# A change to a kernel

A Trainium2 kernel in Tile. Each change is traced through the code before it is run; then its result is given, and at the end why.

## The inputs

From the reference program:

~~~python
D_MODEL = 1024
BATCH = 1
SEQ = 256
DEPTH = 1
HEAD_DIM = 128
MOBA_HEADS = 6
MOBA_BLOCK = 256
MOBA_TOPK = 3
MOBA_QCHUNK = 32
GMLP_GROUPS = 6
GMLP_GROUP_DIM = 128
GMLP_CHUNK = 128
XATTN_HEADS = 4
MEM_LEN = 256
ROPE_THETA = 500000.0
ROT_DIM = HEAD_DIM // 4
EPS = 1e-6
A_WIDTH = MOBA_HEADS * HEAD_DIM
B_WIDTH = GMLP_GROUPS * GMLP_GROUP_DIM
C_WIDTH = XATTN_HEADS * HEAD_DIM
IN_SPLITS = (A_WIDTH, A_WIDTH, A_WIDTH, A_WIDTH, B_WIDTH, B_WIDTH, B_WIDTH, C_WIDTH, C_WIDTH, D_MODEL, D_MODEL, D_MODEL)
IN_WIDTH = 4 * A_WIDTH + 3 * B_WIDTH + 2 * C_WIDTH + 3 * D_MODEL
kernel_name = "hybrid_moba_gmlp_xattn_gated_layer"
_drawn_inputs = setup_inputs
def setup_inputs(seed: int = 0) -> dict:
    key = jax.random.key(seed)
    ks = jax.random.split(key, 16)
    f32 = jnp.float32
    def nrm(k, shape, fan_in):
        return jax.random.normal(k, shape, f32) * (fan_in ** -0.5)
    def gain(k, shape):
        return 1.0 + 0.1 * jax.random.normal(k, shape, f32)
    return {
        "x": jax.random.normal(ks[0], (BATCH, SEQ, D_MODEL), f32),
        "mem": jax.random.normal(ks[1], (BATCH, MEM_LEN, D_MODEL), f32),
        "norm_g": gain(ks[2], (DEPTH, D_MODEL)),
        "mem_norm_g": gain(ks[3], (DEPTH, D_MODEL)),
        "final_norm_g": gain(ks[4], (D_MODEL,)),
        "w_in": nrm(ks[5], (DEPTH, D_MODEL, IN_WIDTH), D_MODEL),
        "w_mem_kv": nrm(ks[6], (DEPTH, D_MODEL, 2 * C_WIDTH), D_MODEL),
        "gmlp_ln_g": gain(ks[7], (DEPTH, B_WIDTH)),
        "w_spatial": nrm(ks[8], (DEPTH, GMLP_GROUPS, GMLP_CHUNK, GMLP_CHUNK), GMLP_CHUNK),
        "b_spatial": gain(ks[9], (DEPTH, GMLP_GROUPS, GMLP_CHUNK)),
        "w_branch_a": nrm(ks[10], (DEPTH, A_WIDTH, D_MODEL), A_WIDTH),
        "w_branch_b": nrm(ks[11], (DEPTH, B_WIDTH, D_MODEL), B_WIDTH),
        "w_branch_c": nrm(ks[12], (DEPTH, C_WIDTH, D_MODEL), C_WIDTH),
        "w_out": nrm(ks[13], (DEPTH, D_MODEL, D_MODEL), D_MODEL),
    }
def setup_inputs(seed=0):
    import zlib
    import numpy as np
    out = dict(_drawn_inputs(seed))
    spreads = {}
    factors = {'mem_norm_g': 8.0, 'gmlp_ln_g': 2.676, 'b_spatial': 4.25}
    for name, (base, spread) in spreads.items():
        noise = np.random.default_rng([zlib.crc32(name.encode()), seed]).standard_normal(out[name].shape)
        drawn = base * np.exp(spread * noise) if base else spread * noise
        out[name] = __import__('jax').numpy.asarray(drawn.astype(out[name].dtype))
    for name, factor in factors.items():
        out[name] = (out[name] * factor).astype(out[name].dtype)
    return out
~~~

## The kernel

This version passes the check below. Parts that the changes do not touch are left out, as marked.

~~~python
from contextlib import ExitStack
import numpy as np
import concourse.bass as bass
import concourse.tile as tile
from concourse import mybir
from concourse._compat import with_exitstack
from concourse.masks import make_identity
F32 = mybir.dt.float32
F32R = mybir.dt.float32r
BF16 = mybir.dt.bfloat16
AF = mybir.ActivationFunctionType
OP = mybir.AluOpType
AX = mybir.AxisListType
PSUM = bass.MemoryType.PSUM
D = 1024
S = 256
KD = D // 128
HA, GB, HC = 6, 6, 4
AW, BW, CW = 768, 768, 512
EPS = 1e-6
SCALE = 128 ** -0.5
NEG = -3.0e38
CH = 1024
PIECE = 2 * CH
NG = 2 * KD
class Clock:
    TABLES = (AF.Sqrt, AF.Exp, AF.Silu, AF.Sigmoid)
    def __init__(self):
        self.t = {"pe": 4.2, "dve": 3.6, "act": 3.6, "pool": 3.6}
        self.at, self.last, self.table = 0.0, None, AF.Sqrt
    def begin(self, ready=0.0):
        self.at, self.last = ready, None
    def step(self, eng, cost):
        hop = 0.0 if self.last in (None, eng) else 0.35 if self.last == "pe" else 0.08
        self.at = self.t[eng] = max(self.t[eng], self.at + hop) + cost
        self.last = eng
# ... lines 37 to 60 left out
    def __init__(self, real, eng, clock):
        self.real, self.eng, self.clock = real, eng, clock
    def __getattr__(self, op):
        real = getattr(self.real, op)
        if op in ("dma_start", "preload_act_table"):
            return real
        def call(out, *args, **kw):
            r = real(out, *args, **kw)
            self.clock.step(self.eng, self.clock.cost(self.eng, op, out, args, kw))
            return r
        return call
class Units:
    def __init__(self, clock, ahead):
        self.clock, self.ahead = clock, ahead
        self.todo, self.done, self.end = [], {}, {}
    def add(self, name, fn, after=(), cost=(0, 0, 0, 0), gap=0, before=(), first=False):
        engines = [e for e, x in zip(("pe", "dve", "act", "pool"), cost) if x] or ["none"]
        unit = (name, fn, tuple(after), engines, gap, tuple(before))
        self.todo.insert(0 if first else len(self.todo), unit)
    def mark(self, name, i, end=None):
        self.done[name] = i
        self.end[name] = self.clock.at if end is None else end
    def slot(self, i, pe):
        k, now = self.clock, self.clock.t["pe"]
        rest = []
# ... lines 86 to 119 left out
def tile_hybrid_layer(ctx: ExitStack, tc: tile.TileContext, xw, memT, mem, x, fin_g, ln_g, w, w_sp, b_sp, rope, out):
    nc = tc.nc
    clock = Clock()
    pe, act_, dve, pool = (Timed(e, n, clock) for e, n in
                           ((nc.tensor, "pe"), (nc.scalar, "act"), (nc.vector, "dve"), (nc.gpsimd, "pool")))
    ctx.enter_context(tc.manual_schedule())
    const = ctx.enter_context(tc.tile_pool(name="const", bufs=1))
    act = ctx.enter_context(tc.tile_pool(name="act", bufs=1))
    wts = ctx.enter_context(tc.tile_pool(name="wts", bufs=1))
    work = ctx.enter_context(tc.tile_pool(name="work", bufs=2))
    psum = ctx.enter_context(tc.tile_pool(name="psum", bufs=1, space=PSUM))
    V = {}
    def slot_tile(name, shape, tag, dt=F32):
        V[name] = act.tile(shape, dt, name=name, tag=tag)
        return V[name]
    def bank():
        return psum.tile([128, 512], F32, name="aux", tag="aux", bufs=4)
    def acc_bank():
        return psum.tile([128, 512], F32, name="acc", tag="acc", bufs=4)
    def tsl(t):
        return slice(t * 128, (t + 1) * 128)
    def hsl(h):
        return slice(h * 128, (h + 1) * 128)
    RAW, SPL, LEAD = 3, 4, 3
    raw, hi, lo = {}, {}, {}
    def raw_alloc(j):
        raw[j] = wts.tile([128, PIECE], F32, name="raw", tag="raw", bufs=RAW)
    def load_part(j, a, b):
        src = bass.AP(tensor=w.tensor, offset=w.offset + j * 128 * PIECE + a, ap=[[PIECE, 128], [1, b - a]])
        nc.sync.dma_start(raw[j][:, a:b], src)
    free = {}
    def load(j):
        free["d", j] = max(clock.t["pe"], free.get(("w", 2 * (j - RAW) + 1), 0.0)) + 5.0
        raw_alloc(j)
        load_part(j, 0, PIECE)
    def split_alloc(c):
        hi[c] = wts.tile([128, CH], F32R, name="hi", tag="hi", bufs=SPL)
        lo[c] = wts.tile([128, CH], F32R, name="lo", tag="lo", bufs=SPL)
    def split_hi(c, a=0, b=CH):
        o = (c % 2) * CH
        act_.activation(hi[c][:, a:b], raw[c // 2][:, o + a:o + b], AF.Copy)
    def split_lo(c, a=0, b=CH):
        o = (c % 2) * CH
        dve.tensor_tensor(lo[c][:, a:b], raw[c // 2][:, o + a:o + b], hi[c][:, a:b].bitcast(F32),
                                OP.subtract)
    def split(c, part):
        if part == "hi":
            clock.begin(max(free.get(c - SPL, 0.0), free["d", c // 2]))
            split_alloc(c)
            split_hi(c)
            free["h", c] = clock.at + 0.08
        else:
            clock.begin(free["h", c])
            split_lo(c)
            free["w", c] = clock.at + 0.08
    def split2(src, dh, dl):
        act_.activation(dh, src, AF.Copy)
        dve.tensor_tensor(dl, src, dh.bitcast(F32), OP.subtract)
    XW = S + 512
    st = [act.tile([128, NG + 4 * XW], F32, name="st0", tag="p1"), act.tile([128, 4 * XW], F32, name="st1", tag="p2")]
    gain = st[0][:, 0:NG]
    gains = const.tile([128, NG], F32, name="gains")
    def st_k(k, a, b):
        o = (NG if k < 4 else 0) + (k % 4) * XW
        return st[k // 4][:, o + a:o + b]
    def load_st(queue, k, a, b):
        o = 0 if k < 4 else -NG - 4 * XW
        row, at = (NG + XW, 0) if k == 0 else (XW, 128 * (NG + k * XW))
        a, b = (a and a + NG, b + NG) if k == 0 else (a, b)
        src = bass.AP(tensor=xw.tensor, offset=xw.offset + at + a, ap=[[row, 128], [1, b - a]])
        o += NG + k * XW if k else 0
        queue.dma_start(st[k // 4][:, o + a:o + b], src)
    def x_k(k):
        return st_k(k, 0, S)
# ... lines 194 to 204 left out
    V["xk"] = act.tile([128, 2, D], F32, name="xk", tag="xr")
    nc.sync.dma_start(V["xk"], x)
    warm = work.tile([128, 512], BF16, name="warm", tag="p", bufs=3)
    nc.vector.memset(warm, 0.0)
    ones = const.tile([128, 128], F32, name="ones")
    nc.vector.memset(ones, 1.0)
    eps = const.tile([128, 1], F32, name="eps")
    nc.vector.memset(eps, EPS)
    ident = const.tile([128, 128], F32, name="ident")
# ... lines 214 to 218 left out
    hh = act.tile([128, KD, S], F32R, name="hh", tag="hh")
    hl = act.tile([128, KD, S], F32R, name="hl", tag="hl")
    def sq_tile():
        return work.tile([128, S], F32, name="sq", tag="sq", bufs=2)
    rstd = const.tile([128, 2], F32, name="rstd")
    rstm = const.tile([128, 2], F32, name="rstm")
    ssx = const.tile([128, 2], F32, name="ssx")
    ssm = const.tile([128, 2], F32, name="ssm")
    bc = {}
    def row_squares(src, acc, junk):
        act_.activation(junk, src, AF.Square, accum_out=acc)
    def rms_rows(acc, dst):
        rt = work.tile([128, 2], F32, name="rt", tag="rt")
        act_.activation(rt, acc, AF.Sqrt, bias=eps, scale=1.0 / D)
        dve.reciprocal(dst, rt)
    def rms_diag(r, name):
        dg = work.tile([128, 2, 128], F32, name="dg", tag="sq", bufs=2)
        for t in range(2):
            dve.tensor_scalar(dg[:, t, :], ident, r[:, t:t + 1], None, op0=OP.mult)
        bc["d" + name] = dg
    def rms_bcast(name):
        p = bank()
        for t in range(2):
            pe.matmul(p[:, tsl(t)], ones, bc["d" + name][:, t, :], start=True, stop=True)
        bc[name] = work.tile([128, S], F32, name="bc", tag="ssq", bufs=2)
        act_.activation(bc[name], p[:, 0:S], AF.Copy)
    def gain_hi(src, g, dh):
        act_.activation(dh, src, AF.Copy, scale=g)
    def gain_lo(src, g, dh, dl):
        dve.scalar_tensor_tensor(dl, src, g, dh.bitcast(F32), op0=OP.mult, op1=OP.subtract)
    for c in range(4):
        split_alloc(c)
# ... lines 251 to 281 left out
            chunks += [("out", c, kh * 4), ("out", c, kh * 4 + 2)]
    n_all = len(chunks)
    n_pieces = n_all // 2
    acc = {}
    U = Units(clock, {"dve": 2.4, "act": 2.4, "pool": 6.0})
    now = [0]
    def mm3(p, s_hi, s_lo, m_hi, m_lo, first, last):
        pe.matmul(p, s_hi, m_hi, start=first, stop=False)
        pe.matmul(p, s_hi, m_lo, start=False, stop=False)
        pe.matmul(p, s_lo, m_hi, start=False, stop=last)
    def scaled_lo(dl, p, f, dh):
        dve.scalar_tensor_tensor(dl, p, f, dh.bitcast(F32), op0=OP.mult, op1=OP.subtract)
    def sub_lo(dl, p, dh):
        dve.tensor_tensor(dl, p, dh.bitcast(F32), OP.subtract)
    def later(name, fn, *args, cost=(0, 0.5, 0, 0), after=()):
        after = list(after) or [f"c{now[0]}"]
        U.add(name, lambda: fn(*args), cost=cost, after=after, first=True)
    def mm_tok(c):
        _, name, o, k0 = chunks[c]
        sh, sl = {"mv": ("mh", "ml"), "sig": ("nh", "nl")}.get(name, (None, None))
        sh, sl = (V[sh], V[sl]) if sh else (hh, hl)
# ... lines 303 to 334 left out
    def evict_v(o):
# ... lines 336 to 339 left out
        for t in range(2):
            p, f = acc["vvb", o][t], rstd[:, t:t + 1]
            n = max(0, min(512, AW - o))
            if n and t == 0:
                h, l = V["v0"][:, 0, o:o + n], V["v0"][:, 1, o:o + n]
                act_.activation(h, p[:, 0:n], AF.Copy, scale=f)
                later(f"v0l{o}", scaled_lo, l, p[:, 0:n], f, h)
            elif n:
                act_.activation(V["v1"][:, o:o + n], p[:, 0:n], AF.Copy, scale=f)
            if n < 512:
                act_.activation(V["vb"][:, t, o + n - AW:o + 512 - AW], p[:, n:512], AF.Copy, scale=f)
        U.mark(f"vvb.{o}", now[0])
    def mm_fea(c):
        _, name, h = chunks[c]
        sh, sl = (V["mh"], V["ml"]) if name == "mk" else (V["nh"], V["nl"])
        p = acc_bank()[:, 0:S]
        for k in range(KD):
            mm3(p, hi[c][:, hsl(k)], lo[c][:, hsl(k)], sh[:, k, :], sl[:, k, :], k == 0, k == KD - 1)
        if name in ("q", "k"):
            if name == "q" and h == 0:
                slot_tile("qk", [128, HA, 2, S], "p1")
            act_.activation(V["qk"][:, h, int(name == "k"), :], p, AF.Copy)
        elif name in ("qc", "mk"):
            if name == "qc" and h == 0:
                slot_tile("cx", [128, 3, HC, S], "p2", F32R)
                slot_tile("qcl", [128, HC, S], "och", F32R)
            if name == "mk" and h == 0:
                slot_tile("mkl", [128, HC, S], "ocl", F32R)
            if name == "qc":
                act_.activation(V["cx"][:, 0, h, :], p, AF.Copy)
                later(f"qcl{h}", sub_lo, V["qcl"][:, h, :], p, V["cx"][:, 0, h, :])
            else:
                tmp = sq_tile()
                dve.tensor_tensor(tmp, p, bc["m"], OP.mult)
                later(f"mkl{h}", sub_lo, V["mkl"][:, h, :], tmp, V["cx"][:, 1, h, :], after=[f"mkh{h}"])
                later(f"mkh{h}", lambda a, b: act_.activation(a, b, AF.Copy), V["cx"][:, 1, h, :], tmp,
                      cost=(0, 0, 0.35, 0))
        elif name == "ub":
            if h == 0:
                slot_tile("ub", [128, GB, S], "ub")
            act_.activation(V["ub"][:, h, :], p, AF.Copy)
        elif name in ("ga", "gc"):
            if h == 0:
                slot_tile(name, [128, HA if name == "ga" else HC, S], name)
            act_.activation(V[name][:, h, :], p, AF.Silu)
        elif name == "gb":
            g = sq_tile()
            act_.activation(g, p, AF.Silu)
            pool.tensor_tensor(V["ub"][:, h, :], V["ub"][:, h, :], g, OP.mult)
        U.mark(f"{name}{h}", now[0])
    mask = const.tile([128, 256], F32, name="mask")
    trig = const.tile([32, 2, S], F32, name="trig")
    wsp = const.tile([128, GB, 128], F32, name="wsp")
    bsb = const.tile([128, GB, 128], F32, name="bsb")
    def setup_consts():
        nc.sync.dma_start(trig, rope)
        nc.gpsimd.memset(mask, 0.0)
        nc.gpsimd.affine_select(out=mask[:, 128:256], in_=mask[:, 128:256], pattern=[[-1, 128]], base=0,
                                channel_multiplier=1, compare_op=OP.is_ge, fill=NEG)
    def rows(a, n):
        return bass.AP(tensor=a.tensor, offset=a.offset, ap=[[0, 128], [1, n]])
    def setup_gmlp():
        nc.sync.dma_start(wsp, w_sp)
        nc.sync.dma_start(bsb.rearrange("p g t -> p (g t)"), rows(b_sp, BW))
        slot_tile("lng", [128, BW], "lng")
        nc.sync.dma_start(V["lng"], rows(ln_g, BW))
        for g in range(GB):
            nc.gpsimd.affine_select(out=wsp[:, g, :], in_=wsp[:, g, :], pattern=[[1, 128]], base=0,
                                    channel_multiplier=-1, compare_op=OP.is_ge, fill=0.0)
    U.mark("xk", 4, 18.5)
    U.add("nxa", lambda: (slot_tile("nh", [128, KD, S], "nh", F32R), slot_tile("nl", [128, KD, S], "nl", F32R)))
    def x_squares():
        for t in range(2):
            row_squares(V["xk"][:, t, :], ssx[:, t:t + 1], act.tile([128, D], F32, name="jx", tag=("och", "ocl")[t]))
        rms_rows(ssx, rstd)
        rms_diag(rstd, "x")
    U.add("xrow", x_squares, after=["xk"], gap=1, cost=(0, 0, 1.9, 0))
    U.add("xrms", lambda: rms_bcast("x"), after=["xrow"], cost=(0.5, 0, 0.4, 0))
    for k in range(KD):
# ... lines 419 to 426 left out
    U.add("consts", setup_consts, after=["xrms"])
    def load_mem():
        for i in range(2):
            slot_tile(f"mt{i}", [128, KD // 2, S], f"mr{i}")
            nc.sync.dma_start(V[f"mt{i}"], memT[:, 4 * i:4 * i + 4, :])
        for t, g in enumerate(("och", "ocl")):
            slot_tile(f"mm{t}", [128, D], g)
            nc.sync.dma_start(V[f"mm{t}"], mem[:, t, :])
    def mem_alloc():
        slot_tile("mh", [128, KD, S], "hh", F32R)
        slot_tile("ml", [128, KD, S], "hl", F32R)
    def mem_k(k):
        return V[f"mt{k // 4}"][:, k % 4, :]
    U.add("load_mem", load_mem, after=["consts"])
# ... lines 441 to 443 left out
    U.add("mrow", lambda: (rms_rows(ssm, rstm), rms_diag(rstm, "m")), after=["msq0", "msq1"],
          cost=(0, 0.6, 0.3, 0))
    U.add("mrms", lambda: rms_bcast("m"), after=["mrow"], gap=2, cost=(0.5, 0, 0.4, 0))
    U.add("gmlp", setup_gmlp, after=["load_mem"], gap=4)
    def load_fin():
        slot_tile("fing", [128, D], "ga")
        nc.sync.dma_start(V["fing"], rows(fin_g, D))
    def rope_unit(h):
        q = V["qk"][0:32, h, :, :]
        sh = work.tile([32, 2, S], F32, name="rs", tag="pth", bufs=2)
        dve.stream_shuffle(sh.rearrange("p a s -> p (a s)"), q.rearrange("p a s -> p (a s)"),
                                 [(i + 16) % 32 for i in range(32)])
        co, si = (trig[:, i, None, :].to_broadcast([32, 2, S]) for i in range(2))
        dve.tensor_tensor(sh, sh, si, OP.mult)
        dve.tensor_tensor(q, q, co, OP.mult)
        dve.tensor_tensor(q, q, sh, OP.add)
    def transpose4(p, blocks):
        for j, src in enumerate(blocks):
            pe.transpose(p[:, hsl(j)], src, ident)
    ST = {}
    def softmax_max(kind, h, mx, srcs):
        nm = work.tile([128, 2], F32, name="nm", tag="nm", bufs=4)
        dve.tensor_scalar(nm, mx, -SCALE, None, op0=OP.mult)
        ST[kind + "m", h] = nm, srcs
    def softmax_exp(kind, h):
        nm, srcs = ST[kind + "m", h]
        sm = work.tile([128, 2], F32, name="sm", tag="sm", bufs=4)
        p = work.tile([128, 512], F32, name="p", tag="p", bufs=3)
        off = [0, srcs[0].shape[-1], srcs[0].shape[-1] + srcs[1].shape[-1]]
        for t in range(2):
            act_.activation(p[:, off[t]:off[t + 1]], srcs[t], AF.Exp, bias=nm[:, t:t + 1], scale=SCALE,
                                 accum_out=sm[:, t:t + 1])
        ST[kind, h] = p, sm, off
    def softmax_norm(kind, h):
        p, sm, off = ST[kind, h]
        rc = work.tile([128, 2], F32, name="rc", tag="rc", bufs=3)
        dve.reciprocal(rc, sm)
        for t in range(2):
            pt = p[:, off[t]:off[t + 1]]
            dve.tensor_scalar(pt, pt, rc[:, t:t + 1], None, op0=OP.mult)
    def a_split_hi(h):
        qk = V["qk"][:, h].rearrange("p a s -> p (a s)")[:, 128:512]
        qh, ql = (work.tile([128, 384], F32R, name=n, tag=n, bufs=2) for n in ("qh", "ql"))
        act_.activation(qh, qk, AF.Copy)
        ST["q", h] = (qk, qh, ql)
    def a_split_lo(h):
        qk, qh, ql = ST["q", h]
        sub_lo(ql, qk, qh)
    def a_scores(h):
        q = V["qk"][:, h]
        _, qh, ql = ST["q", h]
        ps = bank()
        pe.matmul(ps[:, 0:128], q[:, 0, 0:128], q[:, 1, 0:128], start=True, stop=True)
        mm3(ps[:, 128:384], qh[:, 0:128], ql[:, 0:128], qh[:, 128:384], ql[:, 128:384], True, True)
        sc = work.tile([128, 384], F32, name="sc", tag="sc", bufs=2)
        mx = work.tile([128, 2], F32, name="mx", tag="mx", bufs=3)
        for t, (a, b) in enumerate(((0, 128), (128, 384))):
            m = mask[:, 128:256] if t == 0 else mask
            dve.tensor_tensor_reduce(sc[:, a:b], ps[:, a:b], m, 1.0, NEG, OP.add, OP.max,
                                           mx[:, t:t + 1])
        softmax_max("a", h, mx, (sc[:, 0:128], sc[:, 128:384]))
    def p_tiles(kind, h, ps):
        pth, ptl = (work.tile([128, 512], F32R, name=n, tag=n, bufs=2) for n in ("pth", "ptl"))
        ST[kind + "T", h] = (ps, pth, ptl)
        return pth
    def p_lo(kind, h, n):
        ps, pth, ptl = ST[kind + "T", h]
        sub_lo(ptl[:, 0:n], ps[:, 0:n], pth[:, 0:n])
    def a_pT(h):
        p = ST["a", h][0]
        ps = bank()
        transpose4(ps, [p[:, hsl(j)] for j in range(3)])
        pth = p_tiles("a", h, ps)
        act_.activation(pth[:, 0:S], ps[:, 0:S], AF.Copy)
        ST["a1", h] = work.tile([128, 128], F32, name="pt1", tag="pt1", bufs=2)
        act_.activation(ST["a1", h], ps[:, S:S + 128], AF.Copy)
    def a_pv(h):
        _, pth, ptl = ST["aT", h]
        v0 = V["v0"]
        ps = bank()
        mm3(ps[:, 0:S], v0[:, 0, hsl(h)], v0[:, 1, hsl(h)], pth[:, 0:S], ptl[:, 0:S], True, False)
        pe.matmul(ps[:, 128:256], V["v1"][:, hsl(h)], ST["a1", h], start=False, stop=True)
        act_.activation(V["qk"][:, h, 0, :], ps[:, 0:S], AF.Copy)
    def back(stage, n):
        n -= 3 if stage == "p" else 2
        return [] if n < 0 else [f"a{stage}{n}" if n < HA else f"c{stage}{n - HA}"]
    lst = const.tile([128, 2, 2], F32, name="lst")
    lrs = const.tile([128, 2], F32, name="lrs")
    def ln_rstd():
        for t in range(2):
            st = work.tile([128, 2, 6], F32, name="bst", tag="bst")
            for i in range(2):
                dve.bn_stats(st[:, i, :], V["vb"][:, t, 384 * i:384 * (i + 1)])
            dve.bn_aggr(lst[:, t, :], st)
        rt = work.tile([128, 2], F32, name="rt", tag="rt")
        act_.activation(rt, lst[:, :, 1], AF.Sqrt, bias=eps, scale=1.0)
        dve.reciprocal(lrs, rt)
    def ln_apply(t):
        vb = V["vb"][:, t, :]
        dve.tensor_scalar(vb, vb, lst[:, t, 0:1], lrs[:, t:t + 1], op0=OP.subtract, op1=OP.mult)
        pool.tensor_tensor(vb, vb, V["lng"], OP.mult)
    U.add("lnr", ln_rstd, after=["vvb.1024"], cost=(0, 2.2, 0.2, 0))
    for h in range(HA):
        U.add(f"rope{h}", lambda h=h: rope_unit(h), after=[f"q{h}", f"k{h}", "consts"],
              cost=(0, 2.4, 0, 0))
    U.add("mxa", mem_alloc, after=["vvb.1024"])
    U.add("sqrts", lambda: None, after=["lnr", "mrms"])
    for h in range(HA):
        U.add(f"qsh{h}", lambda h=h: a_split_hi(h), after=[f"rope{h}"], cost=(0, 0, 0.45, 0),
              before=[f"as{h - 2}"] if h > 1 else [])
        U.add(f"qsl{h}", lambda h=h: a_split_lo(h), after=[f"qsh{h}"], cost=(0, 0.5, 0, 0))
        U.add(f"as{h}", lambda h=h: a_scores(h), after=[f"qsl{h}"], cost=(0.55, 0.75, 0, 0),
              before=[f"ae{h - 2}"] if h > 1 else [])
        U.add(f"ae{h}", lambda h=h: softmax_exp("a", h), after=[f"as{h}"], cost=(0, 0, 1.0, 0),
              before=["sqrts"] + back("p", h))
        U.add(f"an{h}", lambda h=h: softmax_norm("a", h), after=[f"ae{h}"], cost=(0, 0.5, 0, 0))
        U.add(f"ap{h}", lambda h=h: a_pT(h), after=[f"an{h}"], cost=(0.33, 0, 0.5, 0), before=back("v", h))
        U.add(f"al{h}", lambda h=h: p_lo("a", h, S), after=[f"ap{h}"], cost=(0, 0.35, 0, 0))
        U.add(f"av{h}", lambda h=h: a_pv(h), after=[f"al{h}"], cost=(0.55, 0, 0.3, 0))
    def c_scores(h):
        cx = V["cx"]
        ps = bank()
        for t in range(2):
            mm3(ps[:, t * S:(t + 1) * S], cx[:, 0, h, tsl(t)], V["qcl"][:, h, tsl(t)], cx[:, 1, h, :],
                V["mkl"][:, h, :], True, True)
        mx = work.tile([128, 2], F32, name="mx", tag="mx", bufs=3)
        dve.tensor_reduce(mx, ps.rearrange("p (t k) -> p t k", t=2), axis=AX.X, op=OP.max)
        softmax_max("c", h, mx, (ps[:, 0:256], ps[:, 256:512]))
    def c_pT(h):
        p = ST["c", h][0]
        ps = bank()
        transpose4(ps, [p[:, hsl(j)] for j in (0, 2, 1, 3)])
        act_.activation(p_tiles("c", h, ps), ps, AF.Copy)
    def c_pv(h):
        _, pth, ptl = ST["cT", h]
        if h == 0:
            slot_tile("oc", [128, HC, S], "mr1")
        mv = V["cx"][:, 2].rearrange("p (t a) b -> p t (a b)", t=2)
        ps = bank()
        for m in range(2):
            ms = slice(m * S, (m + 1) * S)
            mm3(ps[:, 0:S], mv[:, m, hsl(h)], V["mvl"][:, m, hsl(h)], pth[:, ms], ptl[:, ms], m == 0, m == 1)
        act_.activation(V["oc"][:, h, :], ps[:, 0:S], AF.Copy)
    for h in range(HC):
        U.add(f"cs{h}", lambda h=h: c_scores(h), after=[f"qcl{h}", f"mkl{h}"], cost=(0.66, 0.7, 0, 0),
              before=[f"ce{h - 2}"] if h > 1 else [])
        U.add(f"ce{h}", lambda h=h: softmax_exp("c", h), after=[f"cs{h}"], cost=(0, 0, 1.1, 0),
              before=["sqrts"] + back("p", HA + h))
        U.add(f"cn{h}", lambda h=h: softmax_norm("c", h), after=[f"ce{h}"], cost=(0, 0.6, 0, 0))
        U.add(f"cp{h}", lambda h=h: c_pT(h), after=[f"cn{h}"], cost=(0.44, 0, 0.5, 0), before=back("v", HA + h))
        U.add(f"cl{h}", lambda h=h: p_lo("c", h, 512), after=[f"cp{h}"], cost=(0, 0.6, 0, 0))
        U.add(f"cv{h}", lambda h=h: c_pv(h), after=[f"cl{h}", "mvl0", "mvl1"], cost=(0.66, 0, 0.3, 0))
    for k in range(KD):
        g = gains[:, KD + k:KD + k + 1]
        U.add(f"mxh{k}", lambda k=k, g=g: gain_hi(mem_k(k), g, V["mh"][:, k, :]), cost=(0, 0, 0.4, 0),
              after=["load_mem", "mxa"])
        U.add(f"mxl{k}", lambda k=k, g=g: gain_lo(mem_k(k), g, V["mh"][:, k, :], V["ml"][:, k, :]), cost=(0, 0.4, 0, 0),
              after=[f"mxh{k}"])
    for t in range(2):
        U.add(f"lna{t}", lambda t=t: ln_apply(t), after=["lnr", "gmlp"], gap=2, before=[f"rope{HA - 1}"],
              cost=(0, 0.5, 0, 1.7))
    def mix_unit(i):
        p = bank()
        pv = p.rearrange("p (g t s) -> p g t s", g=2, t=2)
        for a in range(2):
            g = 2 * i + a
            for t in range(2):
                pe.matmul(pv[:, a, t, :], V["vb"][:, t, hsl(g)], wsp[:, g, :],
                                 start=True, stop=True)
        tmp = work.tile([128, 2, 2, 128], F32, name="mt2", tag="p", bufs=3)
        for a in range(2):
            b = bsb[:, 2 * i + a, None, :].to_broadcast([128, 2, 128])
            dve.tensor_tensor(tmp[:, a], pv[:, a], b, OP.add)
        ST["mix", i] = tmp
    def gate_unit(src, g):
        pool.tensor_tensor(src, src, g, OP.mult)
    def two_split(name, views, after):
        def hi_part():
            src, dh, _ = views()
            act_.activation(dh, src, AF.Copy)
        def lo_part():
            src, dh, dl = views()
            dve.tensor_tensor(dl, src, dh.bitcast(F32), OP.subtract)
        U.add(name + "h", hi_part, after=after, cost=(0, 0, 0.5, 0))
        U.add(name, lo_part, after=[name + "h"], cost=(0, 0.6, 0, 0))
    def alloc(*specs):
        def fn():
            for s in specs:
                slot_tile(*s)
        return fn
    U.add("oaTa", alloc(("ah", [128, HA, S], "hh", F32R), ("al", [128, HA, S], "hl", F32R)), after=["mv.0"])
    for i in range(3):
        hs = slice(2 * i, 2 * i + 2)
        U.add(f"ga_{i}", lambda hs=hs: gate_unit(V["qk"][:, hs, 0, :], V["ga"][:, hs, :]),
              after=[f"av{2 * i}", f"av{2 * i + 1}", f"ga{2 * i + 1}"], cost=(0, 0, 0, 1.2))
        two_split(f"oaT{i}", lambda hs=hs: (V["qk"][:, hs, 0, :], V["ah"][:, hs, :], V["al"][:, hs, :]),
                  [f"ga_{i}", "oaTa"])
    U.add("ocTa", alloc(("och", [128, HC, S], "och", F32R), ("ocl", [128, HC, S], "ocl", F32R)),
          after=[f"cs{h}" for h in range(HC)])
    for i in range(2):
        hs = slice(2 * i, 2 * i + 2)
        U.add(f"gc_{i}", lambda hs=hs: gate_unit(V["oc"][:, hs, :], V["gc"][:, hs, :]),
              after=[f"cv{2 * i}", f"cv{2 * i + 1}", f"gc{2 * i + 1}"], cost=(0, 0, 0, 1.2))
        two_split(f"ocT{i}", lambda hs=hs: (V["oc"][:, hs, :], V["och"][:, hs, :], V["ocl"][:, hs, :]),
                  [f"gc_{i}", "ocTa"])
    for i in range(3):
        U.add(f"mix{i}", lambda i=i: mix_unit(i), after=["lna0", "lna1"], cost=(0.87, 0.7, 0, 0),
              before=[f"cp{HC - 1}", f"gb{2 * i + 1}"], gap=2)
    for i in range(3):
        U.add(f"mg{i}", lambda i=i: pool.tensor_tensor(
            V["ub"][:, 2 * i:2 * i + 2, :].rearrange("p g s -> p (g s)"),
            V["ub"][:, 2 * i:2 * i + 2, :].rearrange("p g s -> p (g s)"),
            ST["mix", i].rearrange("p g t s -> p (g t s)"), OP.mult), after=[f"mix{i}"],
            cost=(0, 0, 0, 1.2))
    U.add("obTa", alloc(("obh", [128, GB, S], "vb", F32R), ("obl", [128, GB, S], "v0", F32R)), after=["mix0", "mix1", "mix2"])
    for i in range(3):
        hs = slice(2 * i, 2 * i + 2)
        two_split(f"obT{i}", lambda hs=hs: (V["ub"][:, hs, :], V["obh"][:, hs, :], V["obl"][:, hs, :]),
                  [f"mg{i}", "obTa"])
    U.add("fin", load_fin, after=["oaT0", "oaT1", "oaT2"], gap=2)
    BR = [("a", k) for k in range(HA)] + [("b", k) for k in range(GB)] + [("c", k) for k in range(HC)]
    def y_split(half, i):
        p = bank()
        transpose4(p, [V[f"sig{t}"][:, half, (2 * i + a) * 128:(2 * i + a + 1) * 128] for a in range(2) for t in range(2)])
        k = 4 * half + 2 * i
        split2(p.rearrange("p (k s) -> p k s", k=2), V["yh"][:, k:k + 2, :], V["yl"][:, k:k + 2, :])
    def mm_br(c):
        _, half, part = chunks[c]
        if half == 0 and part == 0:
            nc.scalar.preload_act_table(AF.Sqrt)
            slot_tile("yh", [128, KD, S], "nh", F32R)
            slot_tile("yl", [128, KD, S], "nl", F32R)
        src = {"a": (V["ah"], V["al"], HA, 0), "b": (V["obh"], V["obl"], GB, 2),
               "c": (V["och"], V["ocl"], HC, 4)}
        for i in range(2):
            br, k = BR[2 * part + i]
            sh, sl, n, gi = src[br]
            if k == 0:
                acc[br] = [acc_bank(), acc_bank()]
            for t in range(2):
                mm3(acc[br][t], sh[:, k, tsl(t)], sl[:, k, tsl(t)], hi[c][:, i * 512:(i + 1) * 512],
# ... lines 685 to 695 left out
    ss = const.tile([128, 2, 4], F32, name="ss")
    fb = const.tile([128, 4], F32, name="fb")
    def mm_out(c, t, a=0, b=512):
        _, col, k0 = chunks[c]
        n = (col, t, a if (col, t) == (1, 1) else 0)
        if n not in acc:
            acc[n] = bank() if n == (1, 1, 256) or not col else acc_bank()
        for i in range(2):
            k = k0 + i
            mm3(acc[n][:, a:b], V["yh"][:, k, tsl(t)], V["yl"][:, k, tsl(t)],
                hi[c][:, i * 512 + a:i * 512 + b], lo[c][:, i * 512 + a:i * 512 + b], k == 0, k == KD - 1)
    def out_part(col, t, a, b, i):
        z = V["xk"][:, t, col * 512 + a:col * 512 + b]
        dve.tensor_tensor(z, acc[col, t, a][:, a:b], z, OP.add)
        jk = work.tile([128, 512], F32, name="jk", tag="p", bufs=3)
        if (col, t, b) == (1, 1, 512):
            dve.tensor_tensor_reduce(jk[:, 0:b - a], z, z, 1.0, 0.0, OP.mult, OP.add, ss[:, t, i:i + 1])
        else:
            act_.activation(jk[:, 0:b - a], z, AF.Square, accum_out=ss[:, t, i:i + 1])
    def out_gain(t, a, b):
        z = V["xk"][:, t, a:b]
        pool.tensor_tensor(z, z, V["fing"][:, a:b], OP.mult)
    def out_bias(t, n):
        s = ss[:, t, 0:1]
        if n == 3:
            dve.tensor_tensor(fb[:, 2:3], s, ss[:, t, 1:2], OP.add)
            s = fb[:, 2:3]
        dve.tensor_scalar(fb[:, t:t + 1], s, 1.0 / D, EPS, op0=OP.mult, op1=OP.add)
    def out_store(t, n):
        rt = work.tile([128, 1], F32, name="rt1", tag="rt1")
        act_.activation(rt, ss[:, t, n - 1:n], AF.Sqrt, bias=fb[:, t:t + 1], scale=1.0 / D)
        rf = work.tile([128, 1], F32, name="rf", tag="rf")
# ... lines 728 to 739 left out
        now[0] = c
# ... lines 741 to 752 left out
        kind = chunks[c][0]
# ... lines 754 to 767 left out
    assert not U.todo, [u[0] for u in U.todo]
# ... lines 769 to 793 left out
def kernel(x, mem, norm_g, mem_norm_g, final_norm_g, w_in, w_mem_kv, gmlp_ln_g, w_spatial, b_spatial,
# ... lines 795 to 797 left out
    def tr(a):
        return a[0].T.reshape(KD, 128, S).transpose(1, 0, 2)
# ... lines 800 to 803 left out
    for nm, n in (("qa", AW), ("ka", AW), ("va", AW), ("ga", AW), ("ub", BW), ("vb", BW), ("gb", BW),
                  ("qc", CW), ("gc", CW), ("ma", D), ("mb", D), ("mc", D)):
        col[nm] = wi[:, o:o + n]
        o += n
    def tok(m):
        r = m.reshape(2, 4, 128, m.shape[1] // 512, 512).transpose(3, 0, 2, 1, 4)
        return r.reshape(-1)
    def fea(m):
        r = m.reshape(KD, 128, m.shape[1] // 256, 2, 128).transpose(2, 1, 3, 0, 4)
        return r.reshape(-1)
    light = np.concatenate([col["ub"], col["ga"]], axis=1).reshape(D, HA, 2, 128)
    qk = np.concatenate([col["qa"].reshape(D, HA, 1, 128), col["ka"].reshape(D, HA, 1, 128), light],
                        axis=2).reshape(D, 4 * AW)
# ... lines 817 to 824 left out
    gains = np.concatenate([np.asarray(norm_g)[0].reshape(KD, 128).T, np.asarray(mem_norm_g)[0].reshape(KD, 128).T],
                           axis=1)
    first = w[:2 * 128 * PIECE].reshape(2, 128, 4, 512).transpose(1, 0, 2, 3).reshape(128, KD, 512)
    xw = np.concatenate([tr(x), first], axis=2)
    xw = [np.concatenate([gains, xw[:, 0]], axis=1)] + [xw[:, k] for k in range(1, KD)]
    pos = np.arange(S, dtype=np.float32)
    inv = (np.float32(500000.0) ** (-np.arange(0, 32, 2, dtype=np.float32) / np.float32(32))).astype(np.float32)
    ang = inv[:, None] * pos[None, :]
    cs, sn = np.cos(ang).astype(np.float32), np.sin(ang).astype(np.float32)
    rope = np.stack([np.concatenate([cs, cs]), np.concatenate([-sn, sn])], axis=1)
    arrays = {
        "xw": np.concatenate([a.reshape(-1) for a in xw]),
        "memT": np.ascontiguousarray(tr(mem)),
        "mem": np.ascontiguousarray(mem[0].reshape(2, 128, D).transpose(1, 0, 2)),
        "x": np.ascontiguousarray(x[0].reshape(2, 128, D).transpose(1, 0, 2)),
        "fin_g": np.ascontiguousarray(final_norm_g), "ln_g": np.ascontiguousarray(np.asarray(gmlp_ln_g)[0]),
        "w": w,
        "w_sp": np.ascontiguousarray(np.asarray(w_spatial)[0].transpose(2, 0, 1)),
# ... lines 843 to 847 left out
    for nm, a in arrays.items():
        feed[f"in_{nm}_dram"] = a
        args.append(nc.dram_tensor(f"in_{nm}_dram", a.shape, mybir.dt.from_np(a.dtype), kind="ExternalInput").ap())
    args.append(nc.dram_tensor("out_0_dram", (128, 2, D), F32, kind="ExternalOutput").ap())
# ... lines 852 to 857 left out
~~~

## The check

Each version is built for the chip and then run in the instruction-level simulator with its race detector on. The run must end, and the outputs must be finite and agree with the reference within bounds. A version can fail by a data race, a semaphore race, a deadlock, NaN or inf, wrong values, a read of memory that it has not written, or a refusal by the build. The simulator fills memory that was never written with NaN and refuses most reads of bytes that still belong to an earlier tile. Tile gives a tile its slot at its first write; tiles of one tag take their slots in the order in which the code first writes them, while other ready work may be reordered; a deadlock over slots is found when the kernel is built.

## Change 1, to the kernel above

~~~diff
--- before.py
+++ after.py
@@ -241,7 +241,7 @@
         for t in range(2):
             pe.matmul(p[:, tsl(t)], ones, bc["d" + name][:, t, :], start=True, stop=True)
         bc[name] = work.tile([128, S], F32, name="bc", tag="ssq", bufs=2)
-        act_.activation(bc[name], p[:, 0:S], AF.Copy)
+        act_.activation(bc[name], p[:, 0:S], AF.Copy, scale=SCALE if name == "m" else 1.0)
     def gain_hi(src, g, dh):
         act_.activation(dh, src, AF.Copy, scale=g)
     def gain_lo(src, g, dh, dl):
@@ -282,7 +282,7 @@
             chunks += [("out", c, kh * 4), ("out", c, kh * 4 + 2)]
     n_all = len(chunks)
     n_pieces = n_all // 2
-    acc = {}
+    acc, ST = {}, {}
     U = Units(clock, {"dve": 2.4, "act": 2.4, "pool": 6.0})
     now = [0]
     def mm3(p, s_hi, s_lo, m_hi, m_lo, first, last):
@@ -349,16 +349,32 @@
             if n < 512:
                 act_.activation(V["vb"][:, t, o + n - AW:o + 512 - AW], p[:, n:512], AF.Copy, scale=f)
         U.mark(f"vvb.{o}", now[0])
+    def two_lo(dl, big, small, dh):
+        t = work.tile([128, S], F32, name="tl", tag="sq", bufs=2)
+        dve.tensor_tensor(t, big, dh.bitcast(F32), OP.subtract)
+        dve.tensor_tensor(dl, t, small, OP.add)
+    def halves(name, dst, big, small):
+        act_.activation(dst, small, AF.Copy)
+        U.mark(name + "'", now[0])
+        U.add(name, lambda: dve.tensor_tensor(dst, dst, big, OP.add), after=[name + "'"], cost=(0, 0.42, 0, 0), first=True)
     def mm_fea(c):
         _, name, h = chunks[c]
-        sh, sl = (V["mh"], V["ml"]) if name == "mk" else (V["nh"], V["nl"])
-        p = acc_bank()[:, 0:S]
-        for k in range(KD):
-            mm3(p, hi[c][:, hsl(k)], lo[c][:, hsl(k)], sh[:, k, :], sl[:, k, :], k == 0, k == KD - 1)
+        p = acc_bank()
+        if name == "mk":
+            p = p[:, 0:S]
+            for k in range(KD):
+                mm3(p, hi[c][:, hsl(k)], lo[c][:, hsl(k)], V["mh"][:, k, :], V["ml"][:, k, :], k == 0, k == KD - 1)
+        else:
+            for k in range(KD):
+                pe.matmul(p, hi[c][:, hsl(k)], V["nx"][:, k].rearrange("p a s -> p (a s)"), start=k == 0, stop=False)
+                pe.matmul(p[:, S:2 * S], lo[c][:, hsl(k)], V["nh"][:, k, :], start=False, stop=k == KD - 1)
+            big, small = p[:, 0:S], p[:, S:2 * S]
         if name in ("q", "k"):
             if name == "q" and h == 0:
                 slot_tile("qk", [128, HA, 2, S], "p1")
-            act_.activation(V["qk"][:, h, int(name == "k"), :], p, AF.Copy)
+            U.mark(f"{name}{h}'", now[0])
+            U.add(f"{name}{h}", lambda: dve.tensor_reduce(V["qk"][:, h, int(name == "k"), :], p.rearrange(
+                "p (a s) -> p s a", a=2), axis=AX.X, op=OP.add), after=[f"{name}{h}'"], cost=(0, 0.7, 0, 0), first=True)
         elif name in ("qc", "mk"):
             if name == "qc" and h == 0:
                 slot_tile("cx", [128, 3, HC, S], "p2", F32R)
@@ -366,8 +382,8 @@
             if name == "mk" and h == 0:
                 slot_tile("mkl", [128, HC, S], "ocl", F32R)
             if name == "qc":
-                act_.activation(V["cx"][:, 0, h, :], p, AF.Copy)
-                later(f"qcl{h}", sub_lo, V["qcl"][:, h, :], p, V["cx"][:, 0, h, :])
+                act_.activation(V["cx"][:, 0, h, :], big, AF.Copy)
+                later(f"qcl{h}", two_lo, V["qcl"][:, h, :], big, small, V["cx"][:, 0, h, :], cost=(0, 0.9, 0, 0))
             else:
                 tmp = sq_tile()
                 dve.tensor_tensor(tmp, p, bc["m"], OP.mult)
@@ -377,18 +393,19 @@
         elif name == "ub":
             if h == 0:
                 slot_tile("ub", [128, GB, S], "ub")
-            act_.activation(V["ub"][:, h, :], p, AF.Copy)
+            halves(f"ub{h}", V["ub"][:, h, :], big, small)
         elif name in ("ga", "gc"):
             if h == 0:
                 slot_tile(name, [128, HA if name == "ga" else HC, S], name)
-            act_.activation(V[name][:, h, :], p, AF.Silu)
+            halves(f"{name}{h}", V[name][:, h, :], big, small)
         elif name == "gb":
-            g = sq_tile()
-            act_.activation(g, p, AF.Silu)
-            pool.tensor_tensor(V["ub"][:, h, :], V["ub"][:, h, :], g, OP.mult)
-        U.mark(f"{name}{h}", now[0])
+            if h == 0:
+                slot_tile("gb", [128, GB, S], "xr")
+            halves(f"gb{h}", V["gb"][:, h, :], big, small)
+        if name == "mk":
+            U.mark(f"mk{h}", now[0])
     mask = const.tile([128, 256], F32, name="mask")
-    trig = const.tile([32, 2, S], F32, name="trig")
+    trig = const.tile([128, 2, S], F32, name="trig")
     wsp = const.tile([128, GB, 128], F32, name="wsp")
     bsb = const.tile([128, GB, 128], F32, name="bsb")
     def setup_consts():
@@ -407,7 +424,10 @@
             nc.gpsimd.affine_select(out=wsp[:, g, :], in_=wsp[:, g, :], pattern=[[1, 128]], base=0,
                                     channel_multiplier=-1, compare_op=OP.is_ge, fill=0.0)
     U.mark("xk", 4, 18.5)
-    U.add("nxa", lambda: (slot_tile("nh", [128, KD, S], "nh", F32R), slot_tile("nl", [128, KD, S], "nl", F32R)))
+    def nx_alloc():
+        n = slot_tile("nx", [128, KD, 2, S], "nx", F32R)
+        V["nh"], V["nl"] = n[:, :, 0, :], n[:, :, 1, :]
+    U.add("nxa", nx_alloc)
     def x_squares():
         for t in range(2):
             row_squares(V["xk"][:, t, :], ssx[:, t:t + 1], act.tile([128, D], F32, name="jx", tag=("och", "ocl")[t]))
@@ -448,30 +468,34 @@
     def load_fin():
         slot_tile("fing", [128, D], "ga")
         nc.sync.dma_start(V["fing"], rows(fin_g, D))
-    def rope_unit(h):
-        q = V["qk"][0:32, h, :, :]
-        sh = work.tile([32, 2, S], F32, name="rs", tag="pth", bufs=2)
-        dve.stream_shuffle(sh.rearrange("p a s -> p (a s)"), q.rearrange("p a s -> p (a s)"),
-                                 [(i + 16) % 32 for i in range(32)])
-        co, si = (trig[:, i, None, :].to_broadcast([32, 2, S]) for i in range(2))
-        dve.tensor_tensor(sh, sh, si, OP.mult)
-        dve.tensor_tensor(q, q, co, OP.mult)
+        V["xk"] = act.tile([128, 2, D], F32, name="xk2", tag="xr")
+        nc.sync.dma_start(V["xk"], x)
+    def turn_in(h, a):
+        if (h % 2, a) == (0, 0):
+            ST["r", h // 2] = work.tile([128, S], F32, name="rq", tag="rq", bufs=1)
+        i = 2 * (h % 2) + a
+        pool.tensor_copy(ST["r", h // 2][32 * i:32 * i + 32, :], V["qk"][0:32, h, a, :])
+    def turn(g):
+        q = ST["r", g]
+        sh = work.tile([128, S], F32, name="rs", tag="pth", bufs=2)
+        dve.stream_shuffle(sh, q, [(i + 16) % 32 for i in range(32)])
+        dve.tensor_tensor(sh, sh, trig[:, 1], OP.mult)
+        dve.tensor_tensor(q, q, trig[:, 0], OP.mult)
         dve.tensor_tensor(q, q, sh, OP.add)
+    def turn_back(h):
+        for a in range(2):
+            i = 2 * (h % 2) + a
+            pool.tensor_copy(V["qk"][0:32, h, a, :], ST["r", h // 2][32 * i:32 * i + 32, :])
     def transpose4(p, blocks):
         for j, src in enumerate(blocks):
             pe.transpose(p[:, hsl(j)], src, ident)
-    ST = {}
-    def softmax_max(kind, h, mx, srcs):
-        nm = work.tile([128, 2], F32, name="nm", tag="nm", bufs=4)
-        dve.tensor_scalar(nm, mx, -SCALE, None, op0=OP.mult)
-        ST[kind + "m", h] = nm, srcs
     def softmax_exp(kind, h):
-        nm, srcs = ST[kind + "m", h]
+        nm, sign, srcs = ST[kind + "m", h]
         sm = work.tile([128, 2], F32, name="sm", tag="sm", bufs=4)
         p = work.tile([128, 512], F32, name="p", tag="p", bufs=3)
         off = [0, srcs[0].shape[-1], srcs[0].shape[-1] + srcs[1].shape[-1]]
         for t in range(2):
-            act_.activation(p[:, off[t]:off[t + 1]], srcs[t], AF.Exp, bias=nm[:, t:t + 1], scale=SCALE,
+            act_.activation(p[:, off[t]:off[t + 1]], srcs[t], AF.Exp, bias=nm[:, t:t + 1], scale=sign,
                                  accum_out=sm[:, t:t + 1])
         ST[kind, h] = p, sm, off
     def softmax_norm(kind, h):
@@ -480,7 +504,7 @@
         dve.reciprocal(rc, sm)
         for t in range(2):
             pt = p[:, off[t]:off[t + 1]]
-            dve.tensor_scalar(pt, pt, rc[:, t:t + 1], None, op0=OP.mult)
+            pool.tensor_scalar(pt, pt, rc[:, t:t + 1], None, op0=OP.mult)
     def a_split_hi(h):
         qk = V["qk"][:, h].rearrange("p a s -> p (a s)")[:, 128:512]
         qh, ql = (work.tile([128, 384], F32R, name=n, tag=n, bufs=2) for n in ("qh", "ql"))
@@ -496,12 +520,11 @@
         pe.matmul(ps[:, 0:128], q[:, 0, 0:128], q[:, 1, 0:128], start=True, stop=True)
         mm3(ps[:, 128:384], qh[:, 0:128], ql[:, 0:128], qh[:, 128:384], ql[:, 128:384], True, True)
         sc = work.tile([128, 384], F32, name="sc", tag="sc", bufs=2)
-        mx = work.tile([128, 2], F32, name="mx", tag="mx", bufs=3)
+        mx = work.tile([128, 2], F32, name="mx", tag="mx", bufs=4)
         for t, (a, b) in enumerate(((0, 128), (128, 384))):
             m = mask[:, 128:256] if t == 0 else mask
-            dve.tensor_tensor_reduce(sc[:, a:b], ps[:, a:b], m, 1.0, NEG, OP.add, OP.max,
-                                           mx[:, t:t + 1])
-        softmax_max("a", h, mx, (sc[:, 0:128], sc[:, 128:384]))
+            dve.tensor_tensor_reduce(sc[:, a:b], ps[:, a:b], m, -SCALE, -NEG, OP.add, OP.min, mx[:, t:t + 1])
+        ST["am", h] = (mx, -1.0, (sc[:, 0:128], sc[:, 128:384]))
     def p_tiles(kind, h, ps):
         pth, ptl = (work.tile([128, 512], F32R, name=n, tag=n, bufs=2) for n in ("pth", "ptl"))
         ST[kind + "T", h] = (ps, pth, ptl)
@@ -543,12 +566,27 @@
         dve.tensor_scalar(vb, vb, lst[:, t, 0:1], lrs[:, t:t + 1], op0=OP.subtract, op1=OP.mult)
         pool.tensor_tensor(vb, vb, V["lng"], OP.mult)
     U.add("lnr", ln_rstd, after=["vvb.1024"], cost=(0, 2.2, 0.2, 0))
-    for h in range(HA):
-        U.add(f"rope{h}", lambda h=h: rope_unit(h), after=[f"q{h}", f"k{h}", "consts"],
-              cost=(0, 2.4, 0, 0))
+    for g in range(HA // 2):
+        for h in (2 * g, 2 * g + 1):
+            for a, n in enumerate("qk"):
+                U.add(f"ti{n}{h}", lambda h=h, a=a: turn_in(h, a), after=[f"{n}{h}"], cost=(0, 0, 0, 0.9),
+                      before=[f"rope{2 * g - 1}"] if g else [])
+        U.add(f"turn{g}", lambda g=g: turn(g), after=[f"ti{n}{h}" for n in "qk" for h in (2 * g, 2 * g + 1)] + ["consts"],
+              cost=(0, 1.8, 0, 0))
+        for h in (2 * g, 2 * g + 1):
+            U.add(f"rope{h}", lambda h=h: turn_back(h), after=[f"turn{g}"], cost=(0, 0, 0, 1.8))
     U.add("mxa", mem_alloc, after=["vvb.1024"])
+    def mem_units():
+        for k in range(KD):
+            g = gains[:, KD + k:KD + k + 1]
+            U.add(f"mxh{k}", lambda k=k, g=g: gain_hi(mem_k(k), g, V["mh"][:, k, :]), cost=(0, 0, 0.4, 0),
+                  after=["load_mem", "mxa"])
+            U.add(f"mxl{k}", lambda k=k, g=g: gain_lo(mem_k(k), g, V["mh"][:, k, :], V["ml"][:, k, :]),
+                  cost=(0, 0.4, 0, 0), after=[f"mxh{k}"])
     U.add("sqrts", lambda: None, after=["lnr", "mrms"])
     for h in range(HA):
+        if h == 2:
+            mem_units()
         U.add(f"qsh{h}", lambda h=h: a_split_hi(h), after=[f"rope{h}"], cost=(0, 0, 0.45, 0),
               before=[f"as{h - 2}"] if h > 1 else [])
         U.add(f"qsl{h}", lambda h=h: a_split_lo(h), after=[f"qsh{h}"], cost=(0, 0.5, 0, 0))
@@ -566,9 +604,9 @@
         for t in range(2):
             mm3(ps[:, t * S:(t + 1) * S], cx[:, 0, h, tsl(t)], V["qcl"][:, h, tsl(t)], cx[:, 1, h, :],
                 V["mkl"][:, h, :], True, True)
-        mx = work.tile([128, 2], F32, name="mx", tag="mx", bufs=3)
-        dve.tensor_reduce(mx, ps.rearrange("p (t k) -> p t k", t=2), axis=AX.X, op=OP.max)
-        softmax_max("c", h, mx, (ps[:, 0:256], ps[:, 256:512]))
+        mx = work.tile([128, 2], F32, name="mx", tag="mx", bufs=4)
+        dve.tensor_reduce(mx, ps.rearrange("p (t k) -> p t k", t=2), axis=AX.X, op=OP.max, negate=True)
+        ST["cm", h] = (mx, 1.0, (ps[:, 0:256], ps[:, 256:512]))
     def c_pT(h):
         p = ST["c", h][0]
         ps = bank()
@@ -593,12 +631,6 @@
         U.add(f"cp{h}", lambda h=h: c_pT(h), after=[f"cn{h}"], cost=(0.44, 0, 0.5, 0), before=back("v", HA + h))
         U.add(f"cl{h}", lambda h=h: p_lo("c", h, 512), after=[f"cp{h}"], cost=(0, 0.6, 0, 0))
         U.add(f"cv{h}", lambda h=h: c_pv(h), after=[f"cl{h}", "mvl0", "mvl1"], cost=(0.66, 0, 0.3, 0))
-    for k in range(KD):
-        g = gains[:, KD + k:KD + k + 1]
-        U.add(f"mxh{k}", lambda k=k, g=g: gain_hi(mem_k(k), g, V["mh"][:, k, :]), cost=(0, 0, 0.4, 0),
-              after=["load_mem", "mxa"])
-        U.add(f"mxl{k}", lambda k=k, g=g: gain_lo(mem_k(k), g, V["mh"][:, k, :], V["ml"][:, k, :]), cost=(0, 0.4, 0, 0),
-              after=[f"mxh{k}"])
     for t in range(2):
         U.add(f"lna{t}", lambda t=t: ln_apply(t), after=["lnr", "gmlp"], gap=2, before=[f"rope{HA - 1}"],
               cost=(0, 0.5, 0, 1.7))
@@ -615,6 +647,17 @@
             b = bsb[:, 2 * i + a, None, :].to_broadcast([128, 2, 128])
             dve.tensor_tensor(tmp[:, a], pv[:, a], b, OP.add)
         ST["mix", i] = tmp
+    def silu(*names):
+        for n in names:
+            for i in range(0, V[n].shape[1], 2):
+                act_.activation(V[n][:, i:i + 2, :], V[n][:, i:i + 2, :], AF.Silu)
+    U.add("sga", lambda: silu("ga"), after=[f"ga{h}" for h in range(HA)], cost=(0, 0, 3.2, 0))
+    U.add("sgc", lambda: silu("gc", "gb"), after=[f"gc{h}" for h in range(HC)] + [f"gb{h}" for h in range(GB)],
+          cost=(0, 0, 4.5, 0), before=[f"ce{h}" for h in range(HC)])
+    for i in range(3):
+        gs = slice(2 * i, 2 * i + 2)
+        U.add(f"gu{i}", lambda gs=gs: pool.tensor_tensor(V["ub"][:, gs, :], V["ub"][:, gs, :], V["gb"][:, gs, :], OP.mult),
+              after=["sgc"], cost=(0, 0, 0, 1.2))
     def gate_unit(src, g):
         pool.tensor_tensor(src, src, g, OP.mult)
     def two_split(name, views, after):
@@ -635,7 +678,7 @@
     for i in range(3):
         hs = slice(2 * i, 2 * i + 2)
         U.add(f"ga_{i}", lambda hs=hs: gate_unit(V["qk"][:, hs, 0, :], V["ga"][:, hs, :]),
-              after=[f"av{2 * i}", f"av{2 * i + 1}", f"ga{2 * i + 1}"], cost=(0, 0, 0, 1.2))
+              after=[f"av{2 * i}", f"av{2 * i + 1}", "sga"], cost=(0, 0, 0, 1.2))
         two_split(f"oaT{i}", lambda hs=hs: (V["qk"][:, hs, 0, :], V["ah"][:, hs, :], V["al"][:, hs, :]),
                   [f"ga_{i}", "oaTa"])
     U.add("ocTa", alloc(("och", [128, HC, S], "och", F32R), ("ocl", [128, HC, S], "ocl", F32R)),
@@ -643,24 +686,24 @@
     for i in range(2):
         hs = slice(2 * i, 2 * i + 2)
         U.add(f"gc_{i}", lambda hs=hs: gate_unit(V["oc"][:, hs, :], V["gc"][:, hs, :]),
-              after=[f"cv{2 * i}", f"cv{2 * i + 1}", f"gc{2 * i + 1}"], cost=(0, 0, 0, 1.2))
+              after=[f"cv{2 * i}", f"cv{2 * i + 1}", "sgc"], cost=(0, 0, 0, 1.2))
         two_split(f"ocT{i}", lambda hs=hs: (V["oc"][:, hs, :], V["och"][:, hs, :], V["ocl"][:, hs, :]),
                   [f"gc_{i}", "ocTa"])
     for i in range(3):
         U.add(f"mix{i}", lambda i=i: mix_unit(i), after=["lna0", "lna1"], cost=(0.87, 0.7, 0, 0),
-              before=[f"cp{HC - 1}", f"gb{2 * i + 1}"], gap=2)
+              before=[f"cp{HC - 1}"], gap=2)
     for i in range(3):
         U.add(f"mg{i}", lambda i=i: pool.tensor_tensor(
             V["ub"][:, 2 * i:2 * i + 2, :].rearrange("p g s -> p (g s)"),
             V["ub"][:, 2 * i:2 * i + 2, :].rearrange("p g s -> p (g s)"),
-            ST["mix", i].rearrange("p g t s -> p (g t s)"), OP.mult), after=[f"mix{i}"],
+            ST["mix", i].rearrange("p g t s -> p (g t s)"), OP.mult), after=[f"mix{i}", f"gu{i}"],
             cost=(0, 0, 0, 1.2))
     U.add("obTa", alloc(("obh", [128, GB, S], "vb", F32R), ("obl", [128, GB, S], "v0", F32R)), after=["mix0", "mix1", "mix2"])
     for i in range(3):
         hs = slice(2 * i, 2 * i + 2)
         two_split(f"obT{i}", lambda hs=hs: (V["ub"][:, hs, :], V["obh"][:, hs, :], V["obl"][:, hs, :]),
                   [f"mg{i}", "obTa"])
-    U.add("fin", load_fin, after=["oaT0", "oaT1", "oaT2"], gap=2)
+    U.add("fin", load_fin, after=["oaT0", "oaT1", "oaT2", "gu0", "gu1", "gu2"], gap=2)
     BR = [("a", k) for k in range(HA)] + [("b", k) for k in range(GB)] + [("c", k) for k in range(HC)]
     def y_split(half, i):
         p = bank()
@@ -671,8 +714,8 @@
         _, half, part = chunks[c]
         if half == 0 and part == 0:
             nc.scalar.preload_act_table(AF.Sqrt)
-            slot_tile("yh", [128, KD, S], "nh", F32R)
-            slot_tile("yl", [128, KD, S], "nl", F32R)
+            y = slot_tile("y", [128, 2, KD, S], "nx", F32R)
+            V["yh"], V["yl"] = y[:, 0], y[:, 1]
         src = {"a": (V["ah"], V["al"], HA, 0), "b": (V["obh"], V["obl"], GB, 2),
                "c": (V["och"], V["ocl"], HC, 4)}
         for i in range(2):
@@ -831,7 +874,7 @@
     inv = (np.float32(500000.0) ** (-np.arange(0, 32, 2, dtype=np.float32) / np.float32(32))).astype(np.float32)
     ang = inv[:, None] * pos[None, :]
     cs, sn = np.cos(ang).astype(np.float32), np.sin(ang).astype(np.float32)
-    rope = np.stack([np.concatenate([cs, cs]), np.concatenate([-sn, sn])], axis=1)
+    rope = np.tile(np.stack([np.concatenate([cs, cs]), np.concatenate([-sn, sn])], axis=1), (4, 1, 1))
     arrays = {
         "xw": np.concatenate([a.reshape(-1) for a in xw]),
         "memT": np.ascontiguousarray(tr(mem)),
~~~

### Trace

1. Hunks in order.
 - `rms_bcast`: `scale=SCALE` for name "m"; tag `ssq`.
 - `ST` is created earlier, beside `acc`.
 - `two_lo` (tag `sq`) and `halves` are added. `mm_fea` accumulates into the full 512-column `acc` bank, and q/k sums, ub, ga, gc and gb become deferred DVE units.
 - gb goes to tag `xr`; `trig` becomes [128,2,S].
 - `nx` [128,KD,2,S] replaces `nh`/`nl` as a tile; `y` shares its tag.
 - `load_fin` reloads `xk`.
 - Rope becomes Pool gather, DVE turn, Pool scatter, through `rq` (bufs=1).
 - The `nm` tile goes; the sign moves into the reductions, in the A branch the scale too; `mx` gets bufs=4. `softmax_norm` multiplies on Pool.
 - The memory gain units move; `sga`, `sgc` and `gu` are added with new `after` lists.
 - The host tiles `rope` four times.

2. `bc["m"]` appears in print only in `dve.tensor_tensor(tmp, p, bc["m"], OP.mult)`. So mk carries SCALE once, and `c_scores` is already scaled. `negate=True` makes mx equal to -max, and Exp uses sign 1.0 with bias mx: exp(s - max). The old form was exp(SCALE*s - SCALE*max). The two agree.

3. A-branch: is the sign right? `tensor_tensor_reduce(sc, ps, m, -SCALE, -NEG, OP.add, OP.min, mx)` gives sc = -SCALE*(ps+m), with the scale on the sum, and a minimum started at 3.0e38. Masked entries become about +2.65e37, so a minimum never picks them while the diagonal is unmasked. Exp takes -1.0*sc + mx = SCALE*(s - max). Masked entries go to exp of a hugely negative finite number, zero. Nothing overflows: 3e38 * 0.088 is finite. The printed call does not spell out where the scale applies; the old value was 1.0, so a residue of doubt stays.

4. Matmul in `mm_fea`. For k=0, `start=True` covers all 512 columns with hi*[nh|nl]; then lo*nh goes into columns 256:512 with `start=False`. The Trainium skill's PSUM page says a matmul without first_mm accumulates where the written bit is set, and the first matmul has just set it. At k=3 both add; at k=7 the second has `stop=True`. Columns 0:256 get hi*nh, columns 256:512 get hi*nl + lo*nh: the three old products. The output is 512 fp32, 2 KiB, one bank. The matmul with `stop=True` writes only columns 256:512, and the PSUM page states that last_mm has no observable effect on hardware. The shape `V["nx"][:, k]` is [128,2,256], contiguous when flattened.

5. Who writes `nx`? `V["nh"]`, `V["nl"]` are views of it, and the existing gain units write by those names (part left out). Both halves are F32R, and `mm_tok` still takes `sh[:, k, ...]`. `y` is [128,2,KD,S], also 16 KiB; `y[:, 0]` is [128,KD,S] as before. Its first write follows the last token and feature reads of `nx` in code order.

6. q/k sums: "p (a s) -> p s a" gives [128,256,2], reduced along X into 256 fp32 values. There is one PSUM input on DVE. The lambda closes over locals of one `mm_fea` call, so neither p nor h moves. `halves` writes dst from `small` on ACT and then adds `big` on DVE: again one PSUM input, fp32 destination. For qc, `two_lo` computes (big - hi) + small, where hi is only big rounded, so hi+lo equals the full sum.

7. Do deferred readers hold `acc` banks too long? There are four; q0, k0, ub0, ub1 fill them and q1 needs the first. q0's sum is inserted with `first=True` and is ready after `q0'`. The same mechanism already serves `later` for qcl. `slot` and `force` are partly left out, so the emission deadline cannot be shown; printed DVE costs (0.42 to 0.9 per chunk) are small against sixteen matmuls. It stays a possibility only.

8. Tag `sq`, two slots: `dg`, mk's `tmp` and now `two_lo`'s t use it; gb's `g` left it. t is written and read within one unit, so it can only wait for an earlier `dg` or `tmp`. Whether qc units fall between `mrow` and `mrms` depends on the left-out chunk order.

9. Rope. `turn_in(0,0)` allocates `rq`, and h=0/1 with a=0/1 fill partitions 0, 32, 64, 96, each 32 rows: all 128 are written before `turn0`, which lists all four. The shuffle rotates by 16 inside each 32-row block, and `np.tile(..., (4,1,1))` puts cos/sin on each block. `turn_back` uses the same i. For g=1 each `ti` waits on `rope1`; `rope0` has the same predecessor and engine and stands earlier in the list. `tiq2` stands before the other three, so the `ST["r", 1]` entry exists by then if list order holds.

10. Pool legality: the copies are SBUF to SBUF, starts at multiples of 32, no PSUM. The GPSIMD page warns that cores are not ordered between Pool instructions; here Pool reads of `rq` follow DVE's write, and of qk follow DVE's sum, both cross-engine dependencies that get waits. `softmax_norm` on Pool reads p and rc, both SBUF.

11. `xr`: does gb destroy the residual? x's first tile is last read by `x_squares`; gb (6 KiB) then takes the 8 KiB slot. `out_part` later needs x, and `load_fin` makes `xk2` and loads it, after `gu0..2`, the last gb readers. If "fin" ran after the first `out_part`, the stale tile would be used. Its other predecessors oaT0..2 precede the branch chunks using `ah`, and obT needs mg, which needs gu; sixteen branch chunks lie before the outputs. The `fin` unit has no engine cost and a gap of 2.

12. Silu order: `sga` follows all ga sums and `ga_i` waits for it. `sgc` follows all gc and gb sums and the four ce; gc_i and gu follow. No cycle: ce needs none of `sgc`, gc_i and gu. `gu` names no `ub{h}`, but those sums belong to chunks whose `acc` banks were reused many chunks earlier. `mg` waits for both mix and gu.

13. `mx` with four buffers is now read by the exp unit, as `nm` with four was; `as{h}` still waits on `ae{h-2}`, so at most a few are live. SBUF growth is about 1 KiB for `rq`, less `nm`; `trig` with 32 rows already reserved its bytes on all partitions.

14. Weighing: no certain fault appears. The riskiest new access is `out_part` reading `V["xk"]` after gb reused its slot, closed by `nc.sync.dma_start(V["xk"], x)` in a unit whose predecessors end before the output chunks. What remains are bank or slot stalls through the left-out scheduler and the exact operand meaning of the fused reduction. The forecast is that the version passes.

Verdict before the run: it passes the check (chance of passing: 72 in 100).

### Result

The version deadlocked.

~~~text
DeadlockException: Deadlock detected!
Tile raw_1032 (needed by I-1033, InstDMACopy from kernel.py::149) is waiting for a slot of tag 'raw' (without tag= or offset=, a tile's tag is its name) of pool 'wts' (bufs=3); all of that tag's slots are held by raw_825, raw_885, raw_959.
Tile rs_951 (needed by I-952, InstStreamShuffle from kernel.py::68) is waiting for a slot of tag 'pth' of pool 'work' (bufs=2); all of that tag's slots are held by pth_933, pth_942.
If the tiles on a line above must be live at the same time, raise bufs= for their tag or give some of them another tag.
  line 895, in kernel: with tile.TileContext(nc) as tc:
~~~

## Trying a fix

The second line of the message is the root. `rs_951`, the scratch of `turn`, waits for one of the two `pth` slots, and both are held by `pth_933` and `pth_942`, the `p_tiles` of two heads. Each is freed only after its `p_lo` on DVE and its `a_pv` on PE. Likely neither head's `p_lo` was emitted before this `turn`: DVE then stops at the shuffle in front of the instruction that frees a slot. The `raw_1032` line likely follows, since `split_lo` runs on DVE too. Change 1 moved rope behind Pool copies, so `turn` now falls among the softmax units, and `back("v", h)` counts only heads. A repair can give `rs` a slot independent of these units. Tag `ssq` does so without new space: `bc["x"]` is dead once `nx` feeds q, leaving only `bc["m"]`.

~~~diff
--- before.py
+++ after.py
@@ -478,5 +478,5 @@
     def turn(g):
         q = ST["r", g]
-        sh = work.tile([128, S], F32, name="rs", tag="pth", bufs=2)
+        sh = work.tile([128, S], F32, name="rs", tag="ssq", bufs=2)
         dve.stream_shuffle(sh, q, [(i + 16) % 32 for i in range(32)])
         dve.tensor_tensor(sh, sh, trig[:, 1], OP.mult)
~~~

Both kinds of `ssq` tile are [128, 256] fp32, so the space total stays. Of two slots at most `bc["m"]` is live when `turn` runs, and `rs` is written and last read inside that unit, so `rms_bcast` is not held up either. A left-out user of `ssq` could upset this count. The deadlock may also have hidden a later one, over `acc`, `sq` or `rq`, or wrong values; that is the larger risk, yet passing is likelier than not. Chance of passing: 70 in 100.

The patched version passed the check.

The run confirms that moving `rs` off `pth` ends the deadlock and that no second fault hid behind it; the patched version was not run on a chip. The patch cures the fault without new space, but `rs` now shares two slots with the `bc` tiles. That `bc["x"]` is dead by then rests on left-out lines. `turn_in` names only `rope{2 * g - 1}`, though `rope{2 * g - 2}` reads `rq` too; list order covers it only if the scheduler, partly left out, keeps that order.

## Why change 1 failed

A tile waits until a slot of its tag is free, and `before=back("v", h)` bounds only the regular holders: `ap{h}` comes after `av{h-2}`, so two heads may fill the tag and nothing orders a borrower after a release. The first kernel's `rope_unit` borrowed the same tag. No printed edge protected it, only the order its units got, since `rope{h}` needed just q, k and `consts`.

On a chip. The build stops while the instructions are being ordered, so no program exists and nothing reaches a chip.

The trace in hindsight. Step 9 went wrong. It followed `rq`, the shuffle and the tables, but never asked which slots `sh` takes; step 1 left that tag out too. The tag is carried over from `rope_unit`, but the unit's predecessors had changed. Setting `turn{g}`'s `after` list beside `back("v", h)` shows the gap.

Step 7 looked for stalls only in the `acc` banks. The message names no such tile, and the patched version has the same bank code. Step 13 counted the bytes of `rq` and the `mx` buffers, but no slots of the moved tile.

Step 10 checked only DVE against Pool. The next group's `turn_in` rewrites `rq` after `turn_back` reads it, Pool against Pool, which it did not visit; the patched version has those lines. The lines that steps 3 and 11 doubted are unchanged in the patched version. Step 14 left slot stalls to the left-out scheduler and called the read of `xk` the riskiest new access, although the tag that decided the run was in print.

To carry over. When a unit that borrows another unit's tag gets new predecessors, recount the tag's live tiles at its new place: the bound on the regular holders must leave a slot for the borrower, or an edge or the emission order must put it after a release that does not need work queued behind it; otherwise give it another tag.
